# Adaptive-norm transformer trunk: differential attention, Fourier mixing, depthwise convolution, gated feed-forwards

A Trainium2 kernel in Tile, and a series of changes to it. Each change is traced through the code, then its result is given.

The kernel runs a trunk of attention and Fourier mixing, a first FFN, a convolution module and a second FFN over `T = 1024` tokens, held as eight channel tiles and two token halves. Matrix operands are split into F32R high and low parts (`split_to`), and `mm3` multiplies them with three TensorE matmuls into PSUM. In the convolution part, pw1 "cells" write PSUM tiles kept in `PS1`, and `pw1_done` joins the two cells of a pair. Depthwise taps are queued in `dq` and `pq` for Vector and GpSimd and are traced by a modelled clock in `work`, while `pw2_half` and the FFN units keep TensorE busy. Data dependences between engines are ordered by Tile; slots come from the five-entry `newps` ring, the `smps` bank, the `wm` weight tiles (three slots for `wh` and `wl`, two for `wr`) and four `nsq` slots.

## The inputs

The reference program's inputs, by name, type and shape:

~~~text
x: float32 [1, 1024, 1024]
c: float32 [1, 1024]
ctx: float32 [1, 256, 1024]
c_ctx: float32 [1024]
ada_w: float32 [2, 1024, 6144]
ada_b: float32 [2, 6144]
mix_norm_g: float32 [2, 1024]
ffn_norm_g: float32 [2, 1024]
ffn_w1: float32 [2, 1024, 2816]
ffn_w3: float32 [2, 1024, 2816]
ffn_w2: float32 [2, 2816, 1024]
ev_w_in: float32 [1, 1024, 2560]
ev_lambda_q1: float32 [1, 64]
ev_lambda_k1: float32 [1, 64]
ev_lambda_q2: float32 [1, 64]
ev_lambda_k2: float32 [1, 64]
ev_subln_g: float32 [1, 128]
ev_fourier_w: float32 [1, 4, 64, 64]
ev_w_out: float32 [1, 1024, 1024]
od_pw1_w: float32 [1, 1024, 2048]
od_pw1_b: float32 [1, 2048]
od_dw_w: float32 [1, 31, 1024]
od_dw_b: float32 [1, 1024]
od_ln_g: float32 [1, 1024]
od_ln_b: float32 [1, 1024]
od_pw2_w: float32 [1, 1024, 1024]
od_pw2_b: float32 [1, 1024]
final_g: float32 [1024]
~~~

## The kernel

This version passes the check below. Parts that the changes do not touch are left out, as marked.

~~~python
import itertools
from contextlib import ExitStack
import numpy as np
import concourse.bass as bass
import concourse.tile as tile
from concourse import mybir
from concourse._compat import with_exitstack
from concourse.masks import make_identity
F32 = mybir.dt.float32
F32R = mybir.dt.float32r
AF = mybir.ActivationFunctionType
ALU = mybir.AluOpType
AX = mybir.AxisListType
PSUM = bass.MemoryType.PSUM
DRAM = bass.MemoryType.DRAM
P = 128
D = 1024
KT = 8
T = 1024
CT = 256
NK = T + CT
HF = 512
DFF = 2816
NFF = DFF // P
HEADS = 6
EPS = 1e-6
LAM0 = 0.2
SCALE = 0.125
TAPS = 31
PAD = 15
NS = 4
NPA, NPB = 13, 11
NDEF = 5
HOLD = 4
HOLB = 2
RES = 2
LEAD = (3.0, 4.0)
NMP = 0
STEPD = ((0, 1, 1, 2, 3, 4, 5), (0, 1, 1, 1, 2, 2, 2))
NFILL = ({0: 2, 1: 2}, {0: 1, 1: 1, 2: 3}, {3: 9}, {0: 2, 1: 2})
LOWF = tuple(range(4, 20))
LNH = (0, 1)
LNL = (1, 1, 0, 1, 0, 1, 0, 1)
NOH = (1, 1)
NEG, NEF = 2, 4
POSB = (0, 1, 1)
NUA = 3
NPR = 3
FQ = (0, 2)
KPQ = 3
MACT = ((1, 0, 1, 0, 1, 0, 1, 0), (1, 0, 1, 0, 0, 0, 1, 0))
MLO = ((1, 1, 1, 1, 0, 1, 0, 0), (0, 0, 0, 1, 0, 1, 0, 1))
ADN = (2, 3, 2, 3, 2, 0)
@with_exitstack
def trunk_kernel(ctx: ExitStack, tc: tile.TileContext, I, out):
    nc = tc.nc
    V, S, G, PE = nc.vector, nc.scalar, nc.gpsimd, nc.tensor
    const = ctx.enter_context(tc.tile_pool(name="const", bufs=1))
    dram = ctx.enter_context(tc.tile_pool(name="dram", bufs=1, space=DRAM))
    hp = ctx.enter_context(tc.tile_pool(name="hp", bufs=8))
    wm = ctx.enter_context(tc.tile_pool(name="wm", bufs=3))
    def sl(h):
        return slice(h * HF, (h + 1) * HF)
    wide = []
    def hpair(h):
        p = [hp.tile([P, HF + (0 if h else 16)], F32R, tag=f"h{x}{h}", name=f"h{x}{h}") for x in "hl"]
        if h == 0:
            wide.append(p)
        return tuple(t[:, 0:HF] for t in p)
    def split_to(pair, src, lo_eng=None):
        hi, lo = pair
        S.copy(hi, src)
        (lo_eng or G).tensor_tensor(lo, src, hi.bitcast(F32), op=ALU.subtract)
        return pair
    def split(src, tag, pool, shape, lo_eng=None):
        return split_to((pool.tile(shape, F32R, tag=tag + "h", name=tag + "h"),
                         pool.tile(shape, F32R, tag=tag + "l", name=tag + "l")), src, lo_eng)
    def mm3(ps, w, x, first, last):
        (wh, wl), (xh, xl) = w, x
        PE.matmul(ps, wh, xh, start=first, stop=False)
        PE.matmul(ps, wl, xh, start=False, stop=False)
        PE.matmul(ps, wh, xl, start=False, stop=last)
# ... lines 83 to 95 left out
    ident = const.tile([P, P], F32, name="ident")
    make_identity(nc, ident)
    ones = const.tile([P, P], F32, name="ones")
    V.memset(ones, 1.0)
    ones_r = const.tile([P, P], F32R, name="ones_r")
    V.tensor_copy(ones_r, ones)
    epsc = const.tile([P, 1], F32, name="epsc")
    V.memset(epsc, EPS)
    vc0 = const.tile([P, P], F32, name="vc0")
    vc1 = const.tile([P, 96], F32, name="vc1")
    dwc = const.tile([P, 2 * 124], F32, name="dwc")
    mod = const.tile([P, 2, 48], F32, name="mod")
    modc = const.tile([P, 16], F32, name="modc")
    ngc = const.tile([P, 32], F32, name="ngc")
    gm = const.tile([P, 4, KT], F32, name="gm")
    gmc = const.tile([P, KT], F32, name="gmc")
    sc = const.tile([P, 16], F32, name="sc")
    neglam = const.tile([P, 1], F32, name="neglam")
    sg = const.tile([P, 1], F32, name="sg")
    mask2 = const.tile([P, 2], F32, name="mask2")
# ... lines 116 to 120 left out
    def ada_half(l, m, c5, svec, raw, pool, psp, store):
        acc = pool.tile([P, HF], F32, tag="acc", name="acc")
# ... lines 123 to 144 left out
    def sumsq_pe(tiles, n, pool, ps):
        for i, t in enumerate(tiles):
            sq = pool.tile([P, n], F32, tag="nsq", name="nsq", bufs=NS)
            S.activation(sq, t, AF.Square)
            PE.matmul(ps[:, :n], ones, sq, start=(i == 0), stop=(i == len(tiles) - 1))
    def neg_rstd(acc, n, inv, pool, ps):
        if acc is not None:
            PE.matmul(ps[:, :n], ones, acc, start=True, stop=True)
        y0 = pool.tile([P, n], F32, tag="ny0", name="ny0")
        S.activation(y0, ps[:, :n], AF.Abs_reciprocal_sqrt, bias=epsc, scale=inv)
        y2 = pool.tile([P, n], F32, tag="nsq", name="ny2", bufs=NS)
# ... lines 156 to 160 left out
    def sumsq(tiles, n, pool):
        acc = None
        for t in tiles:
            sq = pool.tile([P, n], F32, tag="nsq", name="nsq", bufs=NS)
            S.activation(sq, t, AF.Square)
            if acc is None:
                acc = pool.tile([P, n], F32, tag="nacc", name="nacc")
                first = sq
            elif first is not None:
                V.tensor_tensor(acc, first, sq, op=ALU.add)
                first = None
# ... lines 172 to 174 left out
    def modulated(t, y, g, s, n, pool, pair, act=False, lo_eng=None):
        a = pool.tile([P, n], F32, tag="nsq", name="na", bufs=NS)
# ... lines 177 to 182 left out
    def modulate_half(xt, h, y, gc, sc_, pool, m=0):
        return [modulated(xt[j][h], y, gc(j), sc_(j), HF, pool, hpair(h), MACT[m][j], V if MLO[m][j] else G) for j in range(KT)]
    def norm_half(xt, h, gc, sc_, pool, ps, between=None):
        acc = sumsq([xt[j][h] for j in range(KT)], HF, pool)
        if between is not None:
            between()
        y = neg_rstd(acc, HF, 1.0 / D, pool, ps)
        return modulate_half(xt, h, y, gc, sc_, pool)
    xd = dram.tile([KT, P, T], F32, name="xd")
    qd = dram.tile([3, 2, 2, P, T], F32, name="qd")
    kd = dram.tile([3, 2, 2, P, NK], F32, name="kd")
    vd = dram.tile([HEADS, P, 10, P], F32, name="vd")
    fd = dram.tile([2, P, T], F32, name="fd")
    md = dram.tile([2, P, 256], F32, name="md")
    pd = dram.tile([16, P, KT, P], F32, name="pd")
# ... lines 198 to 200 left out
    def table(n, pool, bufs):
        t = tabs[n] = pool.tile([P, 2, 2, 258], F32R, tag="tb", name="tb", bufs=bufs)
        G.dma_start(out=t.rearrange("p i v n -> p (i v n)"), in_=I["dft"][n // 4, n % 4])
    qp = None
    def load_qk(h):
        g, hl = h // 2, h % 2
        q = [[qp.tile([P, 2, HF], F32R, tag=f"q{v}", name=f"q{v}") for v in range(2)] for _ in range(2)]
        kk = qp.tile([P, 2, NK], F32R, tag="kk", name="kk")
# ... lines 209 to 219 left out
    with ExitStack() as ph:
        psg = ph.enter_context(tc.tile_pool(name="ps_a", bufs=6, space=PSUM))
        pss = ph.enter_context(tc.tile_pool(name="ps_s", bufs=2, space=PSUM))
        w2p = ph.enter_context(tc.tile_pool(name="wp_a", bufs=3))
        newps = lambda: psg.tile([P, HF], F32, tag="ps", name="ps")
        smps = lambda: pss.tile([P, HF], F32, tag="pq", name="pq")
        cnt = [0]
        def raw4():
            cnt[0] += 1
            pool = wm if cnt[0] % 2 else w2p
            return pool.tile([P, 4, 256], F32, tag="wr", name="wr", bufs=2)
        w_in = I["w_in"]
        def w_pair(c0, perm, pools=(w2p, wm)):
            res = []
            for kk in range(2):
# ... lines 235 to 238 left out
                hi = pool.tile(shp, F32R, tag="wh", name="wh")
                lo = pool.tile(shp, F32R, tag="wl", name="wl")
                if perm:
                    src = raw.rearrange("p k (m a r) -> p k a m r", m=4, a=2)
                    for k in range(4):
                        S.copy(hi[:, k], src[:, k])
                        V.tensor_tensor(lo[:, k], src[:, k], hi[:, k].bitcast(F32), op=ALU.subtract)
                    hi = hi.rearrange("p k a m r -> p k (a m r)")
                    lo = lo.rearrange("p k a m r -> p k (a m r)")
                else:
                    S.copy(hi, raw)
                    V.tensor_tensor(lo, raw, hi.bitcast(F32), op=ALU.subtract)
                res.append((hi, lo))
            return res
        def wk(w, k, c):
            hi, lo = w[k // 4]
            return hi[:, k % 4, c], lo[:, k % 4, c]
        ld = {}
        def pair_load(p):
            res = []
            for m in range(2):
                for kk in range(2):
                    aw = xtp.tile([P, 4, 256], F32, tag="aw", name="aw", bufs=4)
# ... lines 262 to 265 left out
        def pair_view(t, p):
            return t[:, 0:16].rearrange("p (m j) -> p m j", m=2)[:, :, 2 * p:2 * p + 2]
        def pair_pe(p, aw):
# ... lines 269 to 273 left out
            row = xtp.tile([2, HF], F32, tag="row", name="row", bufs=1)
# ... lines 275 to 281 left out
        def tok_rstd(ss, n, pool):
            y = pool.tile([P, 3, n], F32, tag="yc", name="yc", bufs=2)
# ... lines 284 to 288 left out
        H = [[None] * KT, [None] * KT]
        HC = [None] * KT
        with ExitStack() as st:
            xtp = st.enter_context(tc.tile_pool(name="xtp", bufs=8))
            nw = st.enter_context(tc.tile_pool(name="nw0", bufs=1))
            vr = xtp.tile([P, 2, P], F32, tag="row", name="vr", bufs=1)
# ... lines 295 to 305 left out
            XT = [[None, None] for _ in range(KT)]
            Y = [None, None]
            W = [[None, None], [None, None]]
# ... lines 309 to 315 left out
            def x_half(h, xr):
                ss = nw.tile([P, 3, 4], F32, name=f"ss{h}")
                for q in range(4):
                    for i in range(2):
                        sq = nw.tile([P, HF], F32, tag="nsq", name="sq", bufs=NS)
                        S.activation(sq, xr[q][:, sl(i)], AF.Square, accum_out=ss[:, i, q:q + 1])
                V.tensor_tensor(ss[:, 2], ss[:, 0], ss[:, 1], op=ALU.add)
                for j in range(KT):
# ... lines 324 to 326 left out
                    t = xtp.tile([P, HF], F32, tag=f"xt{h}", name=f"xt{h}")
# ... lines 328 to 330 left out
                dy = nw.tile([P, HF], F32, tag="nsq", name="dy", bufs=NS)
# ... lines 332 to 335 left out
                Y[h] = nw.tile([P, HF], F32, name=f"y{h}")
                S.copy(Y[h], ps)
            def w_load(g, kk):
                raw = raw4()
                nc.sync.dma_start(out=raw, in_=w_in[kk * HF:(kk + 1) * HF, g * 256:(g + 1) * 256].rearrange("(k p) n -> p k n", p=P))
                return raw
            def w_split(g, kk, raw, lo_eng):
                pool = wm if kk else w2p
                hi = pool.tile([P, 4, 2, 4, 32], F32R, tag="wh", name="wh")
                lo = pool.tile([P, 4, 2, 4, 32], F32R, tag="wl", name="wl")
                src = raw.rearrange("p k (m a r) -> p k a m r", m=4, a=2)
                for k in range(4):
                    S.copy(hi[:, k], src[:, k])
                    lo_eng.tensor_tensor(lo[:, k], src[:, k], hi[:, k].bitcast(F32), op=ALU.subtract)
                W[g][kk] = (hi.rearrange("p k a m r -> p k (a m r)"), lo.rearrange("p k a m r -> p k (a m r)"))
            def modulate_pair(p):
                V.scalar_tensor_tensor(gm[:, 0, 2 * p:2 * p + 2], mod[:, 0, 8 + 2 * p:10 + 2 * p], 1.0, ngc[:, 2 * p:2 * p + 2],
                                       op0=ALU.add, op1=ALU.mult)
                for j in (2 * p, 2 * p + 1):
                    for h in range(2):
                        H[h][j] = modulated(XT[j][h], Y[h], gm[:, 0, j:j + 1], mcol(0, 0, j), HF, nw, hpair(h), act=True)
# ... lines 357 to 380 left out
        hcp = ph.enter_context(tc.tile_pool(name="hcp", bufs=17))
        rps = ph.enter_context(ExitStack())
        nw = rps.enter_context(tc.tile_pool(name="nw1", bufs=1))
        rp = rps.enter_context(tc.tile_pool(name="rp", bufs=3))
        adp = rps.enter_context(tc.tile_pool(name="adp", bufs=1))
        ada4 = lambda: adp.tile([P, 4, 256], F32, tag="aw", name="aw", bufs=2)
        cosT = rp.tile([P, T], F32, name="cosT", bufs=1)
        sinT = rp.tile([P, T], F32, name="sinT", bufs=1)
        nc.sync.dma_start(out=cosT, in_=I["cosT"])
        nc.sync.dma_start(out=sinT, in_=I["sinT"])
        def rope_store(psA, psB, h, dst, g):
            cs, sn = cosT[:, sl(h)], sinT[:, sl(h)]
            t = [rp.tile([P, HF], F32, tag=f"t{i}", name=f"t{i}", bufs=2 - i % 2) for i in range(4)]
# ... lines 394 to 396 left out
            V.tensor_tensor(t[3], psB, cs, op=ALU.mult)
            G.tensor_tensor(t[0], t[0], t[1], op=ALU.subtract)
            G.tensor_tensor(t[2], t[2], t[3], op=ALU.add)
            for a, x in ((0, t[0]), (1, t[2])):
# ... lines 401 to 409 left out
                    def done(_, h=h, a=a, pst=pst):
                        if a == 1:
                            rope_store(pst[0], pst[1], h, dst, g)
# ... lines 413 to 426 left out
        vr = nw.tile([P, 2, P], F32, tag="pre", name="vr2", bufs=2)
# ... lines 428 to 437 left out
        lp = nw.tile([P, 2], F32, tag="lp", name="lp")
# ... lines 439 to 442 left out
        S.activation(lp, ps[:, 0:2], AF.Exp)
        V.scalar_tensor_tensor(neglam, lp[:, 1:2], -LAM0, lp[:, 0:1], op0=ALU.add, op1=ALU.subtract)
        for c in range(2):
            tb = nw.tile([P, 2, P], F32, tag="pre", name="tb", bufs=2)
            wf_ = nw.tile([P, 64], F32, tag="wf", name="wf")
# ... lines 448 to 450 left out
            m = nw.tile([P, 256], F32, tag="na", name="m", bufs=2)
# ... lines 452 to 459 left out
        ss = nw.tile([P, 3, 2], F32, name="ssc")
        xc = []
        for q in range(2):
            t = raw4().rearrange("p k n -> p (k n)")
            nc.sync.dma_start(out=t, in_=I["ctx"][q * P:(q + 1) * P, :])
            for i in range(2):
                sq = rp.tile([P, HF], F32, tag="t0", name="sqc", bufs=2)
# ... lines 467 to 473 left out
        for j in range(KT):
# ... lines 475 to 477 left out
            t = hcp.tile([P, CT], F32, tag="hc", name="xct")
# ... lines 479 to 483 left out
        for c in range(2):
            pf = [newps(), newps()]
            def fold(_, c=c, pf=pf):
                f2 = rp.tile([P, HF], F32, tag="t1", name="f2", bufs=1)
                S.copy(f2, pf[1])
                fe = rp.tile([P, HF], F32, tag="t0", name="fe", bufs=2)
                fo = rp.tile([P, HF], F32, tag="t2", name="fo", bufs=2)
                V.tensor_tensor(fe[:, 1:HF], pf[0][:, 1:HF], f2[:, HF - 1:0:-1], op=ALU.add)
                V.tensor_tensor(fo[:, 1:HF], pf[0][:, 1:HF], f2[:, HF - 1:0:-1], op=ALU.subtract)
                S.copy(fe[:, 0:1], pf[0][:, 0:1])
                S.copy(fo[:, 0:1], f2[:, 0:1])
# ... lines 495 to 503 left out
        for j in range(KT):
            a = nw.tile([P, CT], F32, tag="na", name="na", bufs=2)
            V.tensor_scalar(a, xct[j], gmc[:, j:j + 1], modc[:, j:j + 1], op0=ALU.mult, op1=ALU.add)
            HC[j] = split_to((hcp.tile([P, CT], F32R, tag="hc", name="hch"),
                              hcp.tile([P, CT], F32R, tag="hc", name="hcl")), a)
# ... lines 509 to 515 left out
        qp = qps.enter_context(tc.tile_pool(name="qp", bufs=2, side="right", reuse_waits="tile"))
        heads = {0: load_qk(0)}
        fs = fst.enter_context(tc.tile_pool(name="fs", bufs=2, side="right", reuse_waits="tile"))
        fT = [fs.tile([P, T], F32, tag="fT", name="fT") for c in range(2)]
        M = [fs.tile([P, 256], F32, tag="m", name="m") for c in range(2)]
# ... lines 521 to 525 left out
        vtp = ph.enter_context(tc.tile_pool(name="vtp", bufs=3))
        for g in range(3):
            w, wn = wn, w_pair(1536 + 256 * (g + 1), False, (w2p if g == 0 else wm, wm)) if g < 2 else None
            for tt in range(10):
# ... lines 530 to 538 left out
                t = vtp.tile([P, 256], F32, tag="vt", name="vt")
# ... lines 540 to 542 left out
    O = [[None] * KT, [None] * KT]
    V.scalar_tensor_tensor(gm[:, 1, :], mod[:, 0, 32:40], 1.0, ngc[:, 16:24], op0=ALU.add, op1=ALU.mult)
    with ExitStack() as ph:
        ps1 = ph.enter_context(tc.tile_pool(name="ps_f", bufs=8, space=PSUM, reuse_waits="tile"))
        ph.enter_context(fst)
        fp = ph.enter_context(tc.tile_pool(name="fp", bufs=1, reuse_waits="tile"))
        alt = fp.tile([1, 514], F32R, name="alt")
# ... lines 550 to 553 left out
        for tt in range(4):
            for c in range(2):
                ps = ps1.tile([P, HF], F32, tag="ps", name="psab")
# ... lines 557 to 559 left out
                hi = fp.tile([P, 256], F32R, name=f"abh{tt}{c}")
                lo = fp.tile([P, 256], F32R, name=f"abl{tt}{c}")
                S.copy(hi, ps[:, :256])
                V.tensor_tensor(lo, ps[:, :256], hi.bitcast(F32), op=ALU.subtract)
                AB[tt, c] = (hi, lo)
        for c in range(2):
            ps = ps1.tile([P, HF], F32, tag="ps", name="psa2")
            PE.matmul(ps[0:1, 0:P], fT[c][:, HF:HF + 1], M[c][:, 0:P], start=True, stop=True)
            hi = fp.tile([1, P], F32R, name=f"a2h{c}")
            lo = fp.tile([1, P], F32R, name=f"a2l{c}")
            S.copy(hi, ps[0:1, 0:P])
            V.tensor_tensor(lo, ps[0:1, 0:P], hi.bitcast(F32), op=ALU.subtract)
            A2.append((hi, lo))
        EO = [[[None] * 2 for i in range(2)] for c in range(2)]
        for b in range(2):
            nt = 258 - 2 * b
            for c in range(2):
                for i in range(2):
                    EO[c][i][b] = ps1.tile([P, HF], F32, tag="ps", name="pse")
# ... lines 579 to 587 left out
        for c in range(2):
            E = fp.tile([P, 514], F32, tag="E", name="E", bufs=2)
            S.activation(E[:, 0:258], EO[c][0][0][:, 0:258], AF.Copy, scale=1.0 / 256)
            S.activation(E[:, 258:514], EO[c][0][1][:, 0:256], AF.Copy, scale=1.0 / 256)
            z = fp.tile([P, T], F32, tag="z", name="z", bufs=2)
# ... lines 593 to 600 left out
    PS = {}
    ORD = [6, 7, 0, 1, 2, 3, 4, 5]
    turn = itertools.count()
    def psum_ring(name, bufs, **side):
        p = ctx.enter_context(tc.tile_pool(name=f"ps_{name}", bufs=bufs, space=PSUM, reuse_waits="tile", **side))
        PS.setdefault("g", []).extend([p] * bufs)
    newps = lambda: PS["g"][next(turn) % len(PS["g"])].tile([P, HF], F32, tag="ps", name="ps")
    smps = lambda: PS["s"].tile([P, HF], F32, tag="pq", name="pq")
    def wtile(src, shape, pair=None, lo_eng=None):
        raw = wm.tile(shape, F32, tag="wr", name="wr", bufs=2)
        nc.sync.dma_start(out=raw, in_=src)
        if pair is None:
            pair = (wm.tile(shape, F32R, tag="wh", name="wh"), wm.tile(shape, F32R, tag="wl", name="wl"))
        return split_to(pair, raw, lo_eng)
    def wcols(w, c0, pair=None, lo_eng=None):
        return wtile(w[:, c0:c0 + P].rearrange("(k p) n -> p k n", p=P), [P, KT, P], pair, lo_eng)
    with ExitStack() as ph:
        pss = ph.enter_context(ExitStack())
        psS = pss.enter_context(tc.tile_pool(name="psS", bufs=1, space=PSUM, side="right", reuse_waits="tile"))
        psT = ph.enter_context(tc.tile_pool(name="psT", bufs=2, space=PSUM, reuse_waits="tile"))
        psO = ph.enter_context(tc.tile_pool(name="psO", bufs=1, space=PSUM, reuse_waits="tile"))
        ap = ph.enter_context(tc.tile_pool(name="ap", bufs=3, reuse_waits="tile"))
        op = ph.enter_context(tc.tile_pool(name="op", bufs=2, reuse_waits="tile"))
        def load_v(h):
            vv = op.tile([P, 10, P], F32, tag="v", name="vv")
            nc.sync.dma_start(out=vv, in_=vd[h])
            return vv
# ... lines 628 to 630 left out
        U = {}
# ... lines 632 to 634 left out
        def qk(u, o, c, k0, n):
            h, qt = units[u]
            q, kk = heads[h]
            for v in range(2):
                keep(PE.matmul(o, q[qt // 4][v][:, c, (qt % 4) * P:(qt % 4 + 1) * P], kk[:, c, k0:k0 + n], start=(v == 0), stop=(v == 1)))
        def ex(x, c, m):
            o, i, a = ((x["p"][c][:, :T], x["s"][c], x["lm"]) if m else (x["p"][c][:, T:], x["sx"][:, c, :], x["lc"]))
            keep(S.activation(o, i, AF.Exp, bias=x["mx"][:, c:c + 1], scale=SCALE, accum_out=a[:, c:c + 1]))
        def tr(u, g):
            k0, n = (0, 4, 8)[g], (4, 4, 2)[g]
            ps = psT.tile([P, HF], F32, tag="ps", name="pst")
            for i in range(n):
                keep(PE.transpose(out=ps[:, i * P:(i + 1) * P], in_=U[u]["p"][0][:, (k0 + i) * P:(k0 + i + 1) * P], identity=ident))
            U[u]["t"][g] = ps
        def ev(u, g):
            k0, n = (0, 4, 8)[g], (4, 4, 2)[g]
            if u // 2 not in pairs:
                pairs[u // 2] = {"aT": ap.tile([P, 10, 256], F32, tag="aT", name="aT", bufs=2)}
# ... lines 653 to 655 left out
        def av(pr, part):
            x = pairs[pr]
            if part == 0:
                x["o"] = psO.tile([P, 256], F32, tag="o", name="o")
# ... lines 660 to 662 left out
        STEPS = ("ps", "v", "ln", "sq", "t", "y", "o")
        def step(kind, hf):
            if kind == "ps":
                hf["ps"] = psT.tile([P, HF], F32, tag="ps", name="psn")
                keep(PE.matmul(hf["ps"], ones, hf["sq"], start=True, stop=True))
            elif kind == "v":
                hf["v"] = op.tile([P, HF], F32, tag="ov", name="ov")
                keep(S.activation(hf["v"], hf["ps"], AF.Identity, bias=epsc, scale=1.0 / P))
            elif kind == "ln":
                hf["y0"] = op.tile([P, HF], F32, tag="oy0", name="oy0", bufs=1)
                keep(S.activation(hf["y0"], hf["v"], AF.Ln))
                keep(S.activation(hf["y0"], hf["y0"], AF.Exp, scale=-0.5))
            elif kind == "sq":
                hf["y2"] = op.tile([P, HF], F32, tag="osq", name="oy2", bufs=1)
                keep(S.activation(hf["y2"], hf["y0"], AF.Square, scale=float(np.sqrt(0.5))))
            elif kind == "t":
                keep(V.tensor_tensor(hf["v"], hf["v"], hf["y2"], op=ALU.mult))
            elif kind == "y":
                keep(V.scalar_tensor_tensor(hf["v"], hf["v"], -1.5, hf["y0"], op0=ALU.add, op1=ALU.mult))
            elif kind == "o":
                keep(V.scalar_tensor_tensor(hf["ot"], hf["ot"], sg, hf["v"], op0=ALU.mult, op1=ALU.mult))
                hi, lo = hpair(hf["half"])
                keep(S.copy(hi, hf["ot"]))
                keep(G.tensor_tensor(lo, hf["ot"], hi.bitcast(F32), op=ALU.subtract))
                O[hf["half"]][hf["h"]] = (hi, lo)
        OUT, OW, FILL = [], [], []
# ... lines 689 to 697 left out
        NU = len(units)
        ok = lambda u: 0 <= u < NU
        for i in range(NU + 11):
# ... lines 701 to 705 left out
            if ok(i):
# ... lines 707 to 710 left out
                for n in ("mm", "mc", "mx", "lm", "lc"):
                    x[n] = ap.tile([P, 2], F32, tag=n, name=n)
                x["p"] = [ap.tile([P, NK], F32, tag=f"p{c}", name=f"p{c}", bufs=3 - c) for c in range(2)]
                x["s"] = [psS.tile([P, T], F32, tag=f"s{c}", name=f"s{c}") for c in range(2)]
                x["sx"] = psS.tile([P, 2, CT], F32, tag="sx", name="sx")
# ... lines 716 to 725 left out
            if i >= 6 and i % 2 == 0 and ok(i - 6):
                pr = (i - 6) // 2
                h, qt = units[2 * pr]
                if pr % 2 == 0:
                    ot = op.tile([P, HF], F32, tag="ot", name="ot", bufs=3)
# ... lines 731 to 733 left out
                if pr % 2 == 1:
                    cur["sq"] = op.tile([P, HF], F32, tag="osq", name="osq", bufs=1)
# ... lines 736 to 743 left out
            if ok(i - 1):
                y = U[i - 1]
                r = y["r"] = ap.tile([P, 2], F32, tag="r", name="r")
# ... lines 747 to 784 left out
    xa = ctx.enter_context(tc.tile_pool(name="xa", bufs=8))
    nw = ctx.enter_context(tc.tile_pool(name="nw2", bufs=1))
    XT = [[None, None] for _ in range(KT)]
    def load_x(h, pool):
        for j in range(KT):
            t = pool.tile([P, HF], F32, tag="acc", name=f"xt{h}")
            nc.sync.dma_start(out=t, in_=xd[j, :, sl(h)])
            XT[j][h] = t
    def flush(ps, j, h, gate):
        V.scalar_tensor_tensor(XT[j][h], ps, gate, XT[j][h], op0=ALU.mult, op1=ALU.add)
    def out_half(wsrc, xs, h, gate, ks, js=range(KT)):
        for j in js:
            w = wcols(wsrc, j * P)
            gemm([(newps(), lambda k, w=w: (w[0][:, k, :], w[1][:, k, :]), lambda k: xs[k],
                   lambda ps, j=j: flush(ps, j, h, gate(j)))], ks)
    def norm_to(h, gi, l, m, between=None):
        return norm_half(XT, h, gcol(gi), scol(l, m), nw, smps(), between)
    GROUPS = [4, 4, 4, 4, 3, 3]
    class FFN:
        def __init__(self, l, up):
            self.l, self.up, self.HH, self.U, self.done, self.hook = l, up, [None, None], {}, set(), lambda f: None
        def ws(self, f):
            self.hook(f)
            return [wcols(I[n][self.l], f * P) for n in ("w1", "w3")]
        def gate(self, f, h, ps):
            pool = self.up[h]
            uh, ul = self.U[f, h] = (pool.tile([P, HF], F32R, tag="uh", name="uh"), pool.tile([P, HF], F32R, tag="ul", name="ul"))
            s = nw.tile([P, HF], F32, tag="nsq", name="us", bufs=NS)
            S.activation(s, ps[0], AF.Silu)
            V.tensor_tensor(s, s, ps[1], op=ALU.mult)
            S.copy(uh, s)
            V.tensor_tensor(ul, s, uh.bitcast(F32), op=ALU.subtract)
        def stage1(self, f, ws, h):
            ps = [newps(), newps()]
            done = lambda _: self.gate(f, h, ps)
            gemm([(ps[i], lambda k, w=ws[i]: (w[0][:, k, :], w[1][:, k, :]), lambda k: self.HH[h][k],
                   done if i else (lambda _: None)) for i in range(2)], range(KT))
        def w2(self, g, j):
            f0, n = sum(GROUPS[:g]), GROUPS[g]
            return I["w2"][self.l, f0 * P:(f0 + n) * P, j * P:(j + 2) * P].rearrange("(k p) n -> p k n", p=P), (P, n, 256)
# ... lines 825 to 831 left out
                        def done(ps, j=j + jj, h=h):
                            V.scalar_tensor_tensor(XT[j][h][:, c], ps, mcol(self.l, 5, j), XT[j][h][:, c], op0=ALU.mult, op1=ALU.add)
                            if flushed is not None:
                                flushed(j)
# ... lines 836 to 857 left out
    def prep(src, shape=(P, KT, P)):
        raw = wm.tile(list(shape), F32, tag="wr", name="wr", bufs=2)
        nc.sync.dma_start(out=raw, in_=src)
        def go(lo_eng=None):
            return split_to((wm.tile(list(shape), F32R, tag="wh", name="wh"), wm.tile(list(shape), F32R, tag="wl", name="wl")), raw, lo_eng)
        return go
    col = lambda w, c0: w[:, c0:c0 + P].rearrange("(k p) n -> p k n", p=P)
    def prod(outs, k_outer=False, ks=range(KT)):
        seq = [(o, k) for k in ks for o in outs] if k_outer else [(o, k) for o in outs for k in ks]
        for (ps, w, x), k in seq:
            mm3(ps, (w[0][:, k, :], w[1][:, k, :]), x[k], k == 0, k == KT - 1)
    ND = KT - NDEF
    HB = HF + PAD + 1
    HALF = ((0, HF), (HF, T))
    LATE = ((0, 264), (264, HB))
# ... lines 873 to 878 left out
    HH = [None, None]
    HW = []
    def pw1_pair(c):
        raw, wh, wl = (wm.tile([P, KT, P], t, tag=n, name=n, **k) for n, t, k in
# ... lines 883 to 887 left out
    def operand(a, b):
        return [tuple(t[:, a:b] for t in x) for x in HW] if b <= HB else [tuple(t[:, a - HF:b - HF] for t in x) for x in HH[1]]
# ... lines 890 to 898 left out
    PS["s"] = ctx.enter_context(tc.tile_pool(name="pq", bufs=1, space=PSUM, reuse_waits="tile"))
    def ring_more():
        st = ctx.enter_context(ExitStack())
        PS["g"] += [st.enter_context(tc.tile_pool(name="ps_b2", bufs=2, space=PSUM, reuse_waits="tile"))] * 2
        return st
    more = ring_more()
    with ExitStack() as ph:
        xb = ph.enter_context(tc.tile_pool(name="xb0", bufs=8))
        load_x(0, xa)
        load_x(1, xb)
        up = ph.enter_context(tc.tile_pool(name="up0", bufs=10))
        adp = ph.enter_context(tc.tile_pool(name="adp2", bufs=1))
        ada4 = lambda: adp.tile([P, 4, 256], F32, tag="aw", name="aw", bufs=2)
        F = FFN(0, (up, up))
# ... lines 913 to 920 left out
        def low_part(f):
            if f in LOWF:
                c = lows.pop(0)
                _, wl = wcols(I["pw1"], c)
                nc.sync.dma_start(out=pd[c // P], in_=wl.bitcast(F32))
# ... lines 926 to 934 left out
        ACB = []
        def flushed(j):
            if True:
                sq = adp.tile([P, HF], F32, tag="sqb", name="sqb", bufs=2)
                S.activation(sq, XT[j][1], AF.Square)
                if j == 0:
                    ACB.append(adp.tile([P, HF], F32, tag="accb", name="accb"))
# ... lines 942 to 947 left out
            def after(i):
                if i == NMP:
                    HH[0] = modulate_half(XT, 0, neg_rstd(acc, HF, 1.0 / D, nw, smps()), gcol(2), scol(1, 0), nw)
# ... lines 951 to 969 left out
    UP = T + 2 * PAD
    gb = const.tile([P, KT], F32, name="gb")
    V.tensor_tensor(gb, mod[:, 1, 16:24], vc1[:, PW2B:PW2B + 8], op=ALU.mult)
    VH = [None, None]
    accb = ctx.enter_context(tc.tile_pool(name="accb", bufs=8, side="right"))
    acca = ctx.enter_context(ExitStack())
    accp = [acca.enter_context(tc.tile_pool(name="acca", bufs=8, side="right")), accb]
    cst = ctx.enter_context(ExitStack())
    cp = cst.enter_context(tc.tile_pool(name="cp", bufs=2))
    del PS["g"][5:]
    more.close()
    psc = cst.enter_context(tc.tile_pool(name="psc", bufs=1, space=PSUM, reuse_waits="tile"))
    mean = cp.tile([P, P], F32, name="mean", bufs=1)
    V.memset(mean, 1.0 / D)
    ACC = [[accp[h].tile([P, HF], F32, tag="acc", name="acc") for h in range(2)] for _ in range(KT)]
    UT = [[None, None] for _ in range(KT)]
    tap = lambda i, j: dwc[:, i * 8 + j:i * 8 + j + 1]
    win = lambda j, h, i: UT[j][h][:, i:i + HF]
    SM = [None, None]
    keep = tc.keep_in_program_order
    NPL = (NPA, NPB)
    TDVE, TPOOL = 0.79, 1.3
    clock = {"pe": 0.0, "dve": 0.0, "pool": 0.0}
    have = {}
    dq, pq = [[], []], [[], []]
    drained, pooled = set(), set()
    def dve_taps(j, h):
        acc, n = ACC[j][h], NPL[h]
        c = {}
        def first():
            c["ps"] = psc.tile([P, HF], F32, tag=f"cs{h}", name=f"cs{h}")
            keep(V.tensor_scalar(c["ps"], win(j, h, n), tap(n, j), vc1[:, DWB + j:DWB + j + 1], op0=ALU.mult, op1=ALU.add))
        def mid(i):
            keep(V.scalar_tensor_tensor(c["ps"], win(j, h, i), tap(i, j), c["ps"], op0=ALU.mult, op1=ALU.add))
        def both():
            while (j, h) not in pooled:
                pool_op(h)
            keep(V.tensor_tensor(c["ps"], acc, c["ps"], op=ALU.add))
        def end():
            keep(V.scalar_tensor_tensor(acc, win(j, h, TAPS - 1), tap(TAPS - 1, j), c["ps"], op0=ALU.mult, op1=ALU.add))
            drained.add((j, h))
            if j == 1:
                SM[h] = cp.tile([P, HF], F32, tag=f"sm{h}", name="sm", bufs=1)
                keep(G.tensor_tensor(SM[h], ACC[0][h], acc, op=ALU.add))
            elif 1 < j < KT - 1:
                keep(G.tensor_tensor(SM[h], SM[h], acc, op=ALU.add))
            clock["pool"] += TPOOL
        return ([(j, 1, first)] + [(j, 1 if i <= PAD else 2, lambda i=i: mid(i)) for i in range(n + 1, TAPS - 1)]
                + [(j, 2, both), (j, 2, end)])
    def pool_taps(j, h):
        def op(i):
            if i == 1:
                S.activation(ACC[j][h], win(j, h, 0), AF.Copy, scale=tap(0, j))
            pr = cp.tile([P, HF], F32, tag="pr", name="pr", bufs=NPR)
# ... lines 1024 to 1028 left out
    def pool_can(h):
        if not pq[h]:
            return False
        return have.get((pq[h][0][0], h), 0) >= 1
    def pool_op(h):
        assert pool_can(h)
        clock["pool"] += TPOOL
        pq[h].pop(0)[1]()
    def dve_can(h):
        if not dq[h]:
            return False
        j, need, _ = dq[h][0]
        return have.get((j, h), 0) >= need and ((j, h) in pooled or need < 2 or any(x == j for x, _ in pq[h]))
    def dve_op(h):
        assert dve_can(h)
        clock["dve"] += TDVE
        dq[h].pop(0)[2]()
    def work(pe, dve=0.0, pool=0.0):
        for n, x in (("dve", dve), ("pool", pool)):
            clock[n] = max(clock[n], clock["pe"]) + x
        clock["pe"] += pe
        while True:
            p = next((h for h in range(2) if pool_can(h)), None) if clock["pool"] < clock["pe"] + LEAD[1] else None
            d = next((h for h in range(2) if dve_can(h)), None) if clock["dve"] < clock["pe"] + LEAD[0] else None
            if p is None and d is None:
                return
            if p is not None and (d is None or clock["pool"] <= clock["dve"]):
                pool_op(p)
            else:
                dve_op(d)
    def finish(h):
        while dq[h]:
            dve_op(h)
    for h in range(2):
        for j in range(KT):
            dq[h] += dve_taps(j, h)
            pq[h] += pool_taps(j, h)
    def pw1_done(j, a, b, order):
        ps = [PS1.pop((j, a, b, i)) for i in range(2)]
        s = nw.tile([P, HF], F32, tag="nsq", name="sig", bufs=NS)[:, 0:b - a]
        order(S.activation(s, ps[1], AF.Sigmoid, bias=vc1[:, PW1B + 8 + j:PW1B + 9 + j]))
        h, o = (0, PAD) if b <= HB else (1, PAD - HF)
        V.scalar_tensor_tensor(UT[j][h][:, o + a:o + b], ps[0], vc1[:, PW1B + j:PW1B + j + 1], s, op0=ALU.add, op1=ALU.mult)
    def ln_mean(h):
        mu = newps()
        for i, t in enumerate((SM[h], ACC[KT - 1][h])):
            PE.matmul(mu, mean, t, start=(i == 0), stop=(i == 1))
        return mu
    def ln_center(h, mu):
        sqs = []
        for j in range(KT):
            a = ACC[j][h]
            keep(V.tensor_tensor(a, a, mu, op=ALU.subtract))
            sq = nw.tile([P, HF], F32, tag="nsq", name="nsq", bufs=NS)
            S.activation(sq, a, AF.Square)
            sqs.append(sq)
            if j == 2:
                t = cp.tile([P, HF], F32, tag=f"sm{h}", name="lsq", bufs=1)
                keep(V.tensor_tensor(t, sqs[0], sqs[1], op=ALU.add))
            elif j > 2:
                keep(V.tensor_tensor(t, t, sqs[j - 1], op=ALU.add))
        return [t, sqs[KT - 1]]
    def ln_var(sqs):
        ps = smps()
        for i, t in enumerate(sqs):
            PE.matmul(ps, ones, t, start=(i == 0), stop=(i == len(sqs) - 1))
        return neg_rstd(None, HF, 1.0 / D, nw, ps)
    def ln_apply(h, y):
        VH = [hpair(h) for _ in range(KT)]
        for j in range(KT):
            t = ACC[j][h]
            keep(V.tensor_tensor(t, t, y, op=ALU.mult))
            S.activation(t, t, AF.Silu, bias=vc1[:, LNB + j:LNB + j + 1], scale=vc1[:, LNG + j:LNG + j + 1])
            hi, lo = VH[j]
            (V.tensor_copy if LNH[j % 2] else S.copy)(hi, t)
            (V if LNL[j] else G).tensor_tensor(lo, t, hi.bitcast(F32), op=ALU.subtract)
        return VH
    def pw2_half(h, VH, w, after, each=None):
        w = list(w)
        nsq = {}
        acc = nw.tile([P, HF], F32, tag="nacc", name="nacc")
        def add(j):
            if j == 1:
                V.tensor_tensor(acc, nsq[0], nsq[1], op=ALU.add)
            elif j > 1:
                V.tensor_tensor(acc, acc, nsq[j], op=ALU.add)
        ps = {}
        for j in range(KT):
            if j == 0:
                for jj in range(KT):
                    S.activation(XT[jj][h], XT[jj][h], AF.Identity, bias=gb[:, jj:jj + 1])
                ps = {0: newps(), 1: newps()}
                prod([(ps[0], w[0], VH), (ps[1], w[1], VH)], k_outer=True)
            elif j > 1:
                ps[j] = newps()
                prod([(ps[j], w[j], VH)])
            flush(ps[j], j, h, mcol(1, 2, j))
            if j + 3 < KT:
                w.append(prep(col(I["pw2"], (j + 3) * P))(V))
            elif j + 3 == KT and after is not None:
                after()
            nsq[j] = nw.tile([P, HF], F32, tag="nsq", name="nsq", bufs=NS)
            S.activation(nsq[j], XT[j][h], AF.Square)
            if j:
                add(j - 1)
            if each is not None:
                each(j)
        add(KT - 1)
        return acc
    def norm_apply(h, y):
        H = [hpair(h) for _ in range(KT)]
        A = {}
        for j in range(KT + 1):
            if j < KT:
                a = A[j] = nw.tile([P, HF], F32, tag="nsq", name="na", bufs=NS)
                V.tensor_tensor(a, XT[j][h], y, op=ALU.mult)
                S.activation(a, a, AF.Identity, bias=mcol(1, 3, j), scale=gm[:, 3, j:j + 1])
                (V.tensor_copy if NOH[j % 2] else S.copy)(H[j][0], a)
            if j:
                hi, lo = H[j - 1]
                (G if j % 2 else V).tensor_tensor(lo, A[j - 1], hi.bitcast(F32), op=ALU.subtract)
        return H
    def u_tiles(j):
        while j >= NUA and (j - NUA, 0) not in drained:
            dve_op(0)
        ua, ub = UT[j] = [cp.tile([P, HF + 2 * PAD + 1 - x], F32, tag=f"u{x}", name=f"u{x}", bufs=(NUA, 8)[x]) for x in range(2)]
        G.memset(ua[:, 0:PAD], 0.0)
        G.memset(ub[:, PAD + HF:], 0.0)
    def step(order=lambda i: i):
        c = cell()
        pe, dve, pool = 24 * max(0.15, 0.000443 * (c[2] - c[1])), 0.0, 0.0
        for c in [c for c in PS1 if c[3] == 0 and (*c[:3], 1) in PS1]:
            j, a, b, _ = c
# ... lines 1162 to 1164 left out
            pw1_done(j, a, b, order)
            dve += 0.2 + 0.00105 * (b - a)
            if j < ND:
                if a == 0:
                    have[j, 0] = 1
                else:
# ... lines 1171 to 1173 left out
                    have[j, 0] = have[j, 1] = 2
            elif b == HB:
                G.tensor_copy(ub[:, 0:2 * PAD + 1], ua[:, HF:])
                pool += 0.7
                have[j, 0] = 2
            elif a == HB:
                have[j, 1] = 2
        work(pe, dve, pool)
    while len(cells) > 2 * NDEF:
        step()
    def cells_until(t, order=lambda i: i):
        while len(cells) > HOLD and clock["pe"] < t:
            step(order)
    while dq[0] and len(cells) > RES:
        step()
    finish(0)
    cells_until(clock["dve"])
    mu = ln_mean(0)
    sqs = ln_center(0, mu)
    clock["dve"] = max(clock["dve"], clock["pe"] + 1.5) + 6.0
    cells_until(clock["dve"] + 1.0)
    y = ln_var(sqs)
    clock["pe"] = max(clock["pe"], clock["dve"]) + 3.0
    VH = ln_apply(0, y)
    clock["dve"] = clock["pe"] + 12.0
    cells_until(clock["pe"] + 6.0, keep)
    while len(cells) > HOLD:
        step(keep)
    w2 = [prep(col(I["pw2"], j * P))() for j in range(3)]
    acca.close()
    upa = ctx.enter_context(tc.tile_pool(name="upa", bufs=4, side="right", reuse_waits="tile"))
    F = FFN(1, (upa, None))
# ... lines 1206 to 1213 left out
    def unit_weights(lo=None):
        if units and units[0][0] == "f":
            wn[:] = [n(lo) for n in [prep(col(I[n][1], units[0][1] * P)) for n in ("w1", "w3")]]
        elif units:
            wn[:] = [prep(*F.w2(*units[0][1:]))(lo)]
    def unit(k_outer=False, between=None, nxt=True):
        u, w = units.pop(0), list(wn)
        ps = [newps(), newps()]
        if u[0] == "f":
            ab = [(ps[i], w[i], F.HH[0]) for i in range(2)]
            prod(ab[:1] if between else ab, k_outer)
            if between:
                between()
                prod(ab[1:])
        else:
            g, j = u[1:]
            for i in range(2):
                for k in range(GROUPS[g]):
                    mm3(ps[i], (w[0][0][:, k, i * P:(i + 1) * P], w[0][1][:, k, i * P:(i + 1) * P]), F.U[sum(GROUPS[:g]) + k, 0],
                        k == 0, k == GROUPS[g] - 1)
                if between and i == 0:
                    between()
        if nxt:
            unit_weights()
        if u[0] == "f":
            F.gate(u[1], 0, ps)
        else:
            for i in range(2):
                flush(ps[i], j + i, 0, mcol(1, 5, j + i))
    acc = pw2_half(0, VH, w2, None, lambda j: work(5.5, 1.7 + (1.3 if j < 5 else 0)))
    while len(cells) > HOLD - HOLB:
        step()
    y = neg_rstd(acc, HF, 1.0 / D, nw, smps())
    while cells:
        step()
    unit_weights(V)
    F.HH[0] = norm_apply(0, y)
    clock["dve"] += 15.0
    n = 0
    while dq[1] or clock["dve"] > clock["pe"]:
        f = units[0][0] == "f"
        unit(n == 0)
        work(11.0 if f else 5.5, 1.6, 4.9 if f else 2.4)
        n += 1
    mu = ln_mean(1)
    for _ in range(POSB[0]):
        unit()
    sqs = ln_center(1, mu)
    for _ in range(POSB[1]):
        unit()
    y = ln_var(sqs)
    VH = ln_apply(1, y)
    for i in range(POSB[2]):
# ... lines 1267 to 1274 left out
    F.HH[1] = norm_apply(1, y[0])
    while units:
        unit()
    man.close()
    F.up = (upa, ctx.enter_context(tc.tile_pool(name="upb", bufs=5, reuse_waits="tile")))
    with ExitStack() as ph:
        fo = ph.enter_context(tc.tile_pool(name="fo", bufs=2, reuse_waits="tile"))
        grow = fo.tile([P, D], F32, name="grow", bufs=1)
        nc.sync.dma_start(out=grow, in_=I["final_g"].broadcast_to([P, D]))
        V.tensor_scalar(grow, grow, -1.0, None, op0=ALU.mult)
        def final(h, q):
            ss = fo.tile([P, 4], F32, tag="ss", name="ss", bufs=4)
            pst = []
            for jj in range(2):
# ... lines 1289 to 1291 left out
                sq = nw.tile([P, HF], F32, tag="nsq", name="fsq", bufs=NS)
# ... lines 1293 to 1299 left out
            for jj in range(2):
                ot = fo.tile([P, HF], F32, tag="fot", name="fot", bufs=4)
                V.scalar_tensor_tensor(ot, pst[jj], ss[:, 3:4], grow[:, sl(jj)], op0=ALU.mult, op1=ALU.mult)
                nc.sync.dma_start(out=out[(h * 4 + q) * P:(h * 4 + q + 1) * P, sl(jj)], in_=ot)
        def last(g):
            F.stage2(g, (1,), c=slice(0, 256), after=lambda i: final(0, i))
            F.stage2(g, (1,), c=slice(256, HF), after=lambda i: i in FQ and final(1, FQ.index(i)))
            final(1, 2)
            final(1, 3)
        F.run(last)
def _r12(a):
    m, e = np.frexp(np.asarray(a, np.float64))
    return np.ldexp(np.rint(m * 4096.0) / 4096.0, e).astype(np.float32)
def _tables():
    col = np.tile(np.arange(64, dtype=np.float32), 16)
# ... lines 1315 to 1317 left out
    cosT = np.tile(np.cos(ang).astype(np.float32).T, (4, 1))
    sinT = np.tile(np.sin(ang).astype(np.float32).T, (4, 1))
# ... lines 1320 to 1352 left out
def kernel(**inputs):
# ... lines 1354 to 1358 left out
    for k, v in arr.items():
        feeds[f"in_{k}_dram"] = v
        aps[k] = nc.dram_tensor(f"in_{k}_dram", v.shape, mybir.dt.from_np(v.dtype), kind="ExternalInput").ap()
    out = nc.dram_tensor("out_0_dram", (T, D), F32, kind="ExternalOutput").ap()
# ... lines 1363 to 1367 left out
~~~

## The check

Each version is built for the chip and then run in the instruction-level simulator with its race detector on. The run must end, and the outputs must be finite and agree with the reference within bounds. A version can fail by a data race (a PSUM bank conflict among them), a semaphore race, a deadlock, NaN or inf, wrong values, a read of memory that it has not written, or a refusal by the build. The simulator fills memory that was never written with NaN and refuses most reads of bytes that still belong to an earlier tile. Tile gives a tile its slot at its first write; tiles of one tag take their slots in the order in which the code first writes them, while other ready work may be reordered; a deadlock over slots is found when the kernel is built.

## Change 1, to the kernel above

~~~diff
--- before.py
+++ after.py
@@ -1101,7 +1101,7 @@
             S.activation(t, t, AF.Silu, bias=vc1[:, LNB + j:LNB + j + 1], scale=vc1[:, LNG + j:LNG + j + 1])
             hi, lo = VH[j]
             (V.tensor_copy if LNH[j % 2] else S.copy)(hi, t)
-            (V if LNL[j] else G).tensor_tensor(lo, t, hi.bitcast(F32), op=ALU.subtract)
+            (V if LNL[j % 2] else G).tensor_tensor(lo, t, hi.bitcast(F32), op=ALU.subtract)
         return VH
     def pw2_half(h, VH, w, after, each=None):
         w = list(w)
~~~

In `ln_apply` the index into `LNL` becomes `j % 2`, which puts all eight `lo` subtractions on the Vector engine where three of them ran on GpSimd. Two things are to be checked: whether each low-half slot from `hpair(h)` is released by readers that do not wait for Vector work ordered behind these subtractions, and whether each subtraction reads the finished `t` and `hi`.

`LNL[0]` and `LNL[1]` are both 1, so tiles 2, 4 and 6 move from `G` to `V`. `hpair(h)` draws on `hp` with eight slots per tag, and `ln_apply` takes eight pairs, so each slot must be given up by an earlier operand. For `h = 0` those are the `HW` tiles, read by cells with `b <= HB`. `finish(0)` asserts `dve_can`, which needs `have` at 2 for every `(j, 0)`, so those cells are traced before `ln_apply(0, y)`. For `h = 1` they are `HH[1]`, and `while cells: step()` precedes `ln_apply(1, y)`. The readers are TensorE matmuls and, for `HH[1]`, GpSimd copies, all already traced, so none waits for a subtraction here.

On tile `j`, Vector multiplies `t`, `S.activation` applies Silu in place, and `hi` is copied from `t`. `LNH[j % 2]` gives `S.copy` for even `j`, so the three moved subtractions read `t` and `hi` written by ScalarE. Tile records both read-after-write dependences and waits on ScalarE. For its data, ScalarE waits, of the Vector work in `ln_apply`, only for the earlier multiply of the same tile, and the `hi` tiles take their slots in the order of the code, so the order has no cycle.

Verdict: it passes the check.

Result: the version passed the check.

## Change 2, to the kernel above

~~~diff
--- before.py
+++ after.py
@@ -31,8 +31,8 @@
 NS = 4
 NPA, NPB = 13, 11
 NDEF = 5
-HOLD = 4
-HOLB = 2
+HOLD = 3
+HOLB = 1
 RES = 2
 LEAD = (3.0, 4.0)
 NMP = 0
@@ -1082,12 +1082,7 @@
             sq = nw.tile([P, HF], F32, tag="nsq", name="nsq", bufs=NS)
             S.activation(sq, a, AF.Square)
             sqs.append(sq)
-            if j == 2:
-                t = cp.tile([P, HF], F32, tag=f"sm{h}", name="lsq", bufs=1)
-                keep(V.tensor_tensor(t, sqs[0], sqs[1], op=ALU.add))
-            elif j > 2:
-                keep(V.tensor_tensor(t, t, sqs[j - 1], op=ALU.add))
-        return [t, sqs[KT - 1]]
+        return sqs
     def ln_var(sqs):
         ps = smps()
         for i, t in enumerate(sqs):
~~~

`HOLD` becomes 3 and `HOLB` 1, and `ln_center` returns all eight squares for `ln_var` to sum by matmul instead of adding seven on Vector. Two things are to be checked: whether a `PS1` tile waiting for its partner cell is released without waiting for `newps` tiles queued behind it, and whether the four `nsq` slots can be recycled through the matmuls of `ln_var`.

`pw1_done` pops `PS1` entries `for i in range(2)`, so cells come in pairs and their total is even. `cells_until` and `while len(cells) > HOLD: step(keep)` now stop at three cells. An odd number has then run, and one `PS1` tile lacks its partner. Its reader `pw1_done` is traced with that partner, behind `pw2_half(0, ...)`.

`del PS["g"][5:]` cuts the ring to five entries. `pw2_half` takes four for `ps[0]` to `ps[3]`; the fifth call, for `ps[4]`, comes round to the held entry. The three `wh` slots of `wm` belong to `w[4]`, `w[5]` and `w[6]`, whose products are `ps[4]` and the next two, which TensorE, under `tc.manual_schedule`, issues in written order behind it. `w[7]` waits for one, and the partner's `wh` from `pw1_pair` queues behind `w[7]`. So `ps[4]` waits for the partner, the partner for `wh`, and `wh` for `ps[4]`.

The four `nsq` slots do recycle. The `ln_var` matmuls read only `ones` and the squares and write the separate `smps` bank, so each frees a slot for the next square. The ring remains closed.

Verdict: it deadlocks.

Result: the version deadlocked.

~~~text
DeadlockException: Deadlock detected!
Tile ps_14553 (needed by I-14554, InstMatmult from kernel.py::80) is waiting for a slot of tag 'ps' (without tag= or offset=, a tile's tag is its name) of pool 'ps_b1' (bufs=1); all of that tag's slots are held by ps_14217.
Tile wh_14581 (needed by I-14583, InstTensorCopy from kernel.py::72) is waiting for a slot of tag 'wh' (without tag= or offset=, a tile's tag is its name) of pool 'wm' (bufs=3); all of that tag's slots are held by wh_14437, wh_14483, wh_14531.
Tile wr_14806 (needed by I-14809, InstDMACopy from kernel.py::884) is waiting for a slot of tag 'wr' (without tag= or offset=, a tile's tag is its name) of pool 'wm' (bufs=2); all of that tag's slots are held by wr_14579, wr_14746.
[cut]
~~~

## Change 3, to the kernel above

~~~diff
--- before.py
+++ after.py
@@ -1082,12 +1082,7 @@
             sq = nw.tile([P, HF], F32, tag="nsq", name="nsq", bufs=NS)
             S.activation(sq, a, AF.Square)
             sqs.append(sq)
-            if j == 2:
-                t = cp.tile([P, HF], F32, tag=f"sm{h}", name="lsq", bufs=1)
-                keep(V.tensor_tensor(t, sqs[0], sqs[1], op=ALU.add))
-            elif j > 2:
-                keep(V.tensor_tensor(t, t, sqs[j - 1], op=ALU.add))
-        return [t, sqs[KT - 1]]
+        return sqs
     def ln_var(sqs):
         ps = smps()
         for i, t in enumerate(sqs):
~~~

`ln_center` drops its running Vector sum and returns the eight squares, so `ln_var` adds them with eight matmuls instead of two. Two things are to be checked: whether the eight `sqs` tiles can pass through the four `nsq` slots given that their readers are traced later, and whether nothing the `ln_var` matmuls wait on depends on a later `nsq` tile such as `sig` or `us`.

`NS` is 4, and `ln_center` writes eight `nsq` tiles with `S.activation(sq, a, AF.Square)`. Each is read by one matmul in `ln_var`, with `start=(i == 0)` and `stop=(i == len(sqs) - 1)`, so eight products accumulate in one bank. A slot is taken at first write, so the fifth square needs the first matmul to finish. That matmul needs `ones`, the first square and the `smps` tile from pool `pq`, all available without any later square. The subtractions of `mu` take no `nsq` slot, so all eight proceed.

`sig` tiles from `cells_until` are traced behind the eighth square, so they wait for `ln_var`. The `ln_var` matmuls read no `sig` and use no ring entry, but `tc.manual_schedule` keeps TensorE in written order, so they stand behind the matmuls of those cells, at most two, whose ring entries are given up by readers traced ahead of the squares; the change touches neither `HOLD` nor `clock`, so the cells stop at the same counts as before. For `h = 1`, `POSB[1]` puts one unit between: it holds two of the five ring entries, and if it is an `"f"` unit its `us` waits for an `nsq` slot. The `ln_var` matmuls stand behind that unit's matmuls on TensorE, but neither waits for a later `nsq` slot, so they free the slots and `us` follows.

Verdict: it passes the check.

Result: the version passed the check.

## Change 4, to the kernel above

~~~diff
--- before.py
+++ after.py
@@ -31,8 +31,8 @@
 NS = 4
 NPA, NPB = 13, 11
 NDEF = 5
-HOLD = 4
-HOLB = 2
+HOLD = 3
+HOLB = 1
 RES = 2
 LEAD = (3.0, 4.0)
 NMP = 0
~~~

`HOLD` goes from 4 to 3 and `HOLB` from 2 to 1, so one more pw1 cell runs before `pw2_half(0, ...)` and one fewer directly after it. Two things are to be checked: whether a `PS1` tile held for its partner cell frees its slot without waiting for `pw2_half` tiles from `newps`, and whether the `wm` weight tiles of cells and `w2` take slots in a satisfiable order.

`pw1_done` pops `PS1` entries `for i in range(2)`, so cells come in pairs and their total is even. `cells_until` and `while len(cells) > HOLD: step(keep)` stop at three cells, so an odd number has run and one `PS1` tile lacks a partner. `step` calls `pw1_done`, which reads that tile, only when `(*c[:3], 1) in PS1`. The partner is among the three cells left, all traced after `pw2_half(0, ...)`.

`del PS["g"][5:]` cuts the ring to five entries. `pw2_half` takes four for `ps[0]` to `ps[3]`, and the fifth `newps()`, for `ps[4]`, comes round to the entry that the waiting tile holds.

On the `wm` side `wh` has three slots. `w2` fills them and `w[3]` onward take turns as products finish, so at `ps[4]` the holders are `w[4]`, `w[5]` and `w[6]`. Their products are the blocked one and the next two, which TensorE, under `tc.manual_schedule`, issues in written order behind it. `w[7]` waits for a slot, and the partner's `wh` from `pw1_pair` queues behind `w[7]`. Thus `ps[4]` needs the partner, the partner needs `wh`, and `wh` needs `ps[4]`.

Verdict: it deadlocks.

Result: the version deadlocked.

~~~text
DeadlockException: Deadlock detected!
Tile ps_14554 (needed by I-14555, InstMatmult from kernel.py::80) is waiting for a slot of tag 'ps' (without tag= or offset=, a tile's tag is its name) of pool 'ps_b1' (bufs=1); all of that tag's slots are held by ps_14224.
Tile wh_14582 (needed by I-14584, InstTensorCopy from kernel.py::72) is waiting for a slot of tag 'wh' (without tag= or offset=, a tile's tag is its name) of pool 'wm' (bufs=3); all of that tag's slots are held by wh_14438, wh_14484, wh_14532.
Tile wr_14807 (needed by I-14810, InstDMACopy from kernel.py::884) is waiting for a slot of tag 'wr' (without tag= or offset=, a tile's tag is its name) of pool 'wm' (bufs=2); all of that tag's slots are held by wr_14580, wr_14747.
[cut]
~~~
